# A change to a kernel

A Trainium2 kernel in raw Bass. Each change is traced through the code before it is run; then its result is given, and at the end why.

## The inputs

From the reference program:

~~~python
D_MODEL = 2048
BATCH = 1
SEQ = 256
DEPTH = 1
MIX_WIDTH = D_MODEL
RWKV_HEAD_DIM = 64
RWKV_WIDTH = MIX_WIDTH // 2
RWKV_HEADS = RWKV_WIDTH // RWKV_HEAD_DIM
DECAY_LORA = 64
AAA_LORA = 64
GATE_LORA = 160
DIFF_HEAD_DIM = 64
DIFF_V_DIM = 2 * DIFF_HEAD_DIM
DIFF_WIDTH = MIX_WIDTH // 2
DIFF_HEADS = DIFF_WIDTH // DIFF_V_DIM
DIFF_QK_WIDTH = 2 * DIFF_HEADS * DIFF_HEAD_DIM
Q_BLOCK = 128
ROPE_THETA = 10000.0
D_FF = ((8 * D_MODEL // 3 + 255) // 256) * 256
N_BRANCHES = 2
NORM_EPS = 1e-6
RWKV_GN_EPS = 64e-5
SUBLN_EPS = 1e-5
RWKV_SEG_SIZES = (RWKV_WIDTH, RWKV_WIDTH, RWKV_WIDTH, DECAY_LORA, DECAY_LORA, AAA_LORA, AAA_LORA, GATE_LORA)
RWKV_COLS = sum(RWKV_SEG_SIZES)
DIFF_COLS = 2 * DIFF_QK_WIDTH + DIFF_WIDTH
GATE_COLS = N_BRANCHES * D_MODEL
IN_COLS = RWKV_COLS + DIFF_COLS + GATE_COLS
kernel_name = 'hybrid_rwkv7_diffattn_macaron_encoder'
~~~

The reference program's inputs, by name, type and shape:

~~~text
x: float32 [1, 256, 2048]
ffn1_pre_g: float32 [1, 2048]
ffn1_w_gu: float32 [1, 2048, 11264]
ffn1_w_down: float32 [1, 5632, 2048]
ffn1_post_g: float32 [1, 2048]
mix_pre_g: float32 [1, 2048]
w_in: float32 [1, 2048, 10656]
mu_prev: float32 [1, 3488]
mu_next: float32 [1, 3488]
w0: float32 [1, 2, 1024]
w_up: float32 [1, 2, 64, 1024]
a0: float32 [1, 2, 1024]
a_up: float32 [1, 2, 64, 1024]
g_up: float32 [1, 160, 1024]
k_k: float32 [1, 1024]
k_a: float32 [1, 1024]
r_k: float32 [1, 16, 64]
gn_w: float32 [1, 1024]
gn_b: float32 [1, 1024]
lambda_q1: float32 [1, 64]
lambda_k1: float32 [1, 64]
lambda_q2: float32 [1, 64]
lambda_k2: float32 [1, 64]
subln_g: float32 [1, 128]
w_branch_a: float32 [1, 1024, 2048]
w_branch_b: float32 [1, 1024, 2048]
w_out: float32 [1, 2048, 2048]
mix_post_g: float32 [1, 2048]
ffn2_pre_g: float32 [1, 2048]
ffn2_w_gu: float32 [1, 2048, 11264]
ffn2_w_down: float32 [1, 5632, 2048]
ffn2_post_g: float32 [1, 2048]
~~~

## The kernel

This version passes the check below. Parts that the changes do not touch are left out, as marked.

~~~python
import math
from contextlib import ExitStack
import numpy as np
import concourse.bass as bass
from concourse import mybir
F32 = mybir.dt.float32
F32R = mybir.dt.float32r
ALU = mybir.AluOpType
ACT = mybir.ActivationFunctionType
AX = mybir.AxisListType
P = 128
D = 2048
# ... lines 13 to 16 left out
CW = 512
RING = 4
# ... lines 19 to 22 left out
NH = 16
RW = 1024
LORA = 64
GLORA = 160
RCOLS = 3 * RW + 4 * LORA + GLORA
DCOLS = 3 * 1024
# ... lines 29 to 34 stand in the diff
SUBLN_EPS = 1e-5
LAM_INIT = 0.8 - 0.6 * math.exp(-0.3 * 0)
DECAY = math.exp(-0.5)
QSLOTS = 1 + NM * 3 * NC_ + 2 * NC_
IN_CHUNKS = (3, 2, 3, 3, 2, 3, 2, 3, 3, 2, 3, 2, 3, 3, 2, 3)
IN_ROPE, IN_HEADS = 4, (2, 2, 0)
assert 6 + sum(IN_CHUNKS) == 48
# ... lines 42 to 68 left out
def layer(nc, a, out):
# ... lines 70 to 85 left out
    class Pass:
        def __init__(self, chunks, slots, unroll, width, source, pairs=2):
            self.n0, self.q0, self.stride = Pass.n, Pass.q, 2 // pairs
            self.chunks, self.slots, self.unroll, self.width, self.source = chunks, slots, unroll, width, source
            self.turns = chunks // unroll
            assert chunks % unroll == 0
            Pass.n += chunks * slots
            Pass.q += chunks * self.stride
            assert self.turns == 1 or (unroll * slots % RING == 0 and unroll % 2 == 0)
        def end(self, i, u):
            return self.n0 + (i * self.unroll + u + 1) * self.slots
# ... lines 97 to 109 left out
        ps = []
# ... lines 111 to 119 left out
    p_gate = Pass(8, 8, 2, CW, lambda i, u, j: rows_cols(wi, 0, j, RCOLS + DCOLS + (2 * i + u) * CW, CW))
# ... lines 121 to 124 left out
    passes = [p for g in ffn1 for p in g] + [p_lora, p_rw, p_dif, p_gate, p_ya, p_yb, p_out] + [p for g in ffn2 for p in g]
    def scratch(name, shape):
        return nc.dram_tensor(name, shape, F32).ap()
    h_dram = scratch("h_dram", (T, D))
    dif_dram = scratch("dif_dram", (T, DCOLS))
    gate_dram = scratch("gate_dram", (T, 2 * D))
    v_dram = scratch("v_dram", (NPAIR, P, T))
    g_dram = scratch("g_dram", (NPAIR, P, T))
# ... lines 133 to 138 stand in the diff
            return ctx.enter_context(nc.semaphore(name))
        def sb(scope, name, shape, dt=F32):
            return scope.enter_context(nc.sbuf_tensor(name, shape, dt))
        ps = ctx.enter_context(nc.psum_tensor("ps", [P, 8, 512], F32))
        kc = sb(ctx, "kc", [P, K_END])
# ... lines 144 to 146 left out
        raw = sb(ctx, "raw", [P, RING, SB, CW])
        whi = sb(ctx, "whi", [P, RING, SB, CW], F32R)
        wlo = sb(ctx, "wlo", [P, RING, SB, CW], F32R)
# ... lines 150 to 153 left out
        def room(*names):
            scope = ExitStack()
            tiles = [sb(scope, *n) for n in names]
            return scope, tiles
        def ffn_room(tag):
            return room(("h" + tag, [P, NT, D]), ("f" + tag, [P, NT, D]),
# ... lines 160 to 164 left out
        s_proj, (proj, ybuf, lgd, gupa, gupb, sqb, s16, selt1, _, vst, gst) = room(
# ... lines 166 to 170 left out
        s_q, (q, beta, pend) = room(("q", [P, QSLOTS, C]), ("beta", [P, NM, T]), ("pend", [P, NM, NC_]))
        s_rk, (rr, kr, kkn, wup, aup, lwa) = room(
            ("rr", [P, NPAIR, T]), ("kr", [P, NPAIR, T]), ("kkn", [P, NPAIR, T]),
            ("wup", [P, RW]), ("aup", [P, RW]), ("lwa", [P, 2, T]))
        bst, vb1 = (q[:, QSLOTS - 8 + 4 * i:QSLOTS - 4 + 4 * i, :].rearrange("p c t -> p (c t)") for i in range(2))
        s_e, (dst_a, tz, ie, eie, ld, aa, kd, kds, nst) = room(
            ("dst_a", [P, 2, NT, CW]), ("tz", [P, 2, T]), ("ie", [P, 2, T]), ("eie", [P, 3, T]), ("ld", [P, T]), ("aa", [P, T]), ("kd", [P, T]),
# ... lines 178 to 189 stand in the diff
        s_qkv, (qk, va, mg) = room(("qk", [P, NT, 2 * RW]), ("va", [P, NT, RW]), ("mg", [P, D // CW, NT, CW]))
        ra, rb, pa, pb = (mg[:, i, :, :].rearrange("p t c -> p (t c)") for i in range(4))
        s_n, (selt2, bo, gg, osq, o16) = room(
            ("selt2", [NH, NPAIR * P]), ("bo", [P, NPAIR, T]), ("gg", [P, NPAIR, T]), ("osq", [P, 2, T]), ("o16", [NH, 4, T]))
        s_n.close()
        s_t, (qt_, kt_, lamv, lamb, mx, su, pex, am, amt, ov, oj, os_, gbuf, mt) = room(
# ... lines 196 to 204 left out
        landed = [sem(f"landed{s}") for s in range(RING)]
        hi_ready = sem("hi_ready")
        lo_ready = sem("lo_ready")
        slots_used = sem("slots_used")
        pair_free = [sem("pair_free0"), sem("pair_free1")]
        act_link, dve_link, pool_link = sem("act_link"), sem("dve_link"), sem("pool_link")
        id_in, c_in, g1_in, vr_in, par_in = (sem(n) for n in ("id_in", "c_in", "g1_in", "vr_in", "par_in"))
        x_in = [sem(f"x_in{c}") for c in range(D // CW)]
        vr_zero, vec_t, vec_copied, vec_ready = (sem(n) for n in ("vr_zero", "vec_t", "vec_copied", "vec_ready"))
        ss_ready, ms_ready, rstd_ready = (sem(n) for n in ("ss_ready", "ms_ready", "rstd_ready"))
        fs_ready, fg_ready = sem("fs_ready"), sem("fg_ready")
        ut_done, ut_hi, ut_lo = sem("ut_done"), sem("ut_hi"), sem("ut_lo")
        hm_t, ht_hi, ht_lo = sem("hm_t"), sem("ht_hi"), sem("ht_lo")
        gain_in, h_ready, h_saved, h_back, out_done = (sem(n) for n in ("gain_in", "h_ready", "h_saved", "h_back", "out_done"))
        st_out = [sem("st_out0"), sem("st_out1")]
        sh_t, sh_y, shifted, v_out0, v_out1 = (sem(n) for n in ("sh_t", "sh_y", "shifted", "v_out0", "v_out1"))
        lora_act, gd_ready = sem("lora_act"), sem("gd_ready")
        kk_raw, kk_sq, kk_sum, kk_max, kk_sqrt, kk_rec, kk_bc, kk_ready = (
            sem(n) for n in ("kk_raw", "kk_sq", "kk_sum", "kk_max", "kk_sqrt", "kk_rec", "kk_bc", "kk_ready"))
        g_mm, g_st = sem("g_mm"), sem("g_st")
        g_out = [sem("g_out0"), sem("g_out1")]
# ... lines 226 to 233 stand in the diff
                             "gh_mm", "gh_ready"))
        s_mm, s_ready, o_mm, o_ready = sem("s_mm"), sem("s_ready"), sem("o_mm"), sem("o_ready")
        gn_sum, gn_mean, gn_bc, gn_cent, gn_sq, gn_var, gn_varv, gn_sqrt, gn_rec, gn_bc2, gn_in, ya_y, ya_hi, ya_lo = (
            sem(n) for n in ("gn_sum", "gn_mean", "gn_bc", "gn_cent", "gn_sq", "gn_var", "gn_varv", "gn_sqrt",
                             "gn_rec", "gn_bc2", "gn_in", "ya_y", "ya_hi", "ya_lo"))
        at_in, lam_sum, lam_exp, roped, qt_mm, qt_ready = (
            sem(n) for n in ("at_in", "lam_sum", "lam_exp", "roped", "qt_mm", "qt_ready"))
        sc_mm, mx_ready, ex_p, am_ready, am_t, amt_ready, pv_mm, pv_sq, pv_ms, pv_rs, yb_ready, yb_t, yb_hi, yb_lo = (
            sem(n) for n in ("sc_mm", "mx_ready", "ex_p", "am_ready", "am_t", "amt_ready", "pv_mm", "pv_sq", "pv_ms",
                             "pv_rs", "yb_ready", "yb_t", "yb_hi", "yb_lo"))
        vr_ready, ik_ready = sem("vr_ready"), sem("ik_ready")
        k_in, k_roped = sem("k_in"), sem("k_roped")
        gt_in = [sem("gt_in0"), sem("gt_in1")]
        mg_ready = sem("mg_ready")
        SS = {e: slice(6 * e, 6 * e + 2) for e in range(6)}
        MS = {e: slice(6 * e + 2, 6 * e + 4) for e in range(6)}
        RS = {e: slice(6 * e + 4, 6 * e + 6) for e in range(6)}
        HALF = slice(40, 48)
        QS = slice(48, 56)
        def slot_of(p, u, j):
            return (p.n0 + u * p.slots + j) % RING
        def walk(eng, p, slot, hooks=(), carried=(), skip=0):
            def turn(i, first):
                for k in range(p.unroll * p.slots):
                    if not (first and k < skip):
                        slot(p.n0 + i * (p.unroll * p.slots) + k, i, k // p.slots, k % p.slots)
                    for at, fn in carried if first else ():
                        if at == k:
                            fn()
                    for at, lag, fn in hooks:
                        if at == k and not (first and lag):
                            fn(i - lag)
            turn(0, True)
            if p.turns > 1:
                with eng.Fori(1, p.turns) as i:
                    turn(i, False)
            return [(at, (lambda fn=fn: fn(p.turns - 1))) for at, lag, fn in hooks if lag]
        LEAD = RING - 1
        def in_steps(p, slot, hooks, then, skip=0):
            for n in range(p.chunks * p.slots):
                i, k = divmod(n, p.unroll * p.slots)
                if n >= skip:
                    slot(p.n0 + n, i, k // p.slots, k % p.slots)
                for at, lag, fn in hooks:
                    if at == k and i >= lag:
                        fn(i - lag)
                yield
            for fn in then:
                fn()
                yield
        W_IN = [(p, i, u) for p in (p_lora, p_rw, p_dif) for i in range(p.turns) for u in range(p.unroll)]
        def chunk_steps(chunks, slot, out, then, skip=0):
            late, n = None, 0
            for p, i, u in chunks:
                for j in range(p.slots):
                    if n >= skip:
                        slot(p)(p.n0 + (i * p.unroll + u) * p.slots + j, i, u, j)
# ... lines 291 to 295 left out
            for k, fn in enumerate(then):
                fn()
# ... lines 298 to 300 left out
        def filler(steps):
            def fill(k):
                for _ in range(k):
                    next(steps, None)
            return fill
        def each_chunk(p, fn):
            if p.unroll == 1:
                return [(3, 1, lambda i: fn(i, 0))]
            return [(3, 1, lambda i: fn(i, 1)), (p.slots + 3, 0, lambda i: fn(i, 0))]
# ... lines 310 to 320 left out
        def _(sp):
            for p in passes:
                def load(n, i, u, j, p=p):
                    s = slot_of(p, u, j)
                    if not (isinstance(n, int) and n < RING):
                        sp.wait_ge(lo_ready, n - RING + 1)
# ... lines 327 to 334 left out
        def rope(engine, x_, t, a_, b_, done, before, queue):
# ... lines 336 to 342 left out
            engine.tensor_tensor(xv[:, :, 1, :], av[:, :, 1, :], bv[:, :, 1, :], ALU.add).then_inc(done, 1)
            queue.wait_ge(done, 2 * before + 2)
        @block.scalar
        def _(act):
            links = [0]
            def link(ins):
                links[0] += 1
                ins.then_inc(act_link, 1)
                act.wait_ge(act_link, links[0])
            def split_hi(p):
                def slot(n, i, u, j):
                    s = slot_of(p, u, j)
                    k = p.n0 + u * p.slots + j
                    act.wait_ge(landed[s], i * (16 * p.unroll * p.slots // RING) + 16 * (k // RING + 1))
                    if not (isinstance(n, int) and n < RING):
                        act.wait_ge(slots_used, n - RING + 1)
                    nc.scalar.activation(whi[:, s, :, 0:p.width], raw[:, s, :, 0:p.width], ACT.Copy).then_inc(hi_ready, 1)
                return slot
# ... lines 361 to 371 left out
            def blocks_hi(e, col, k0, k1):
                for k in range(k0, k1):
                    act.wait_ge(ut_done, ut_base(e) + k + 1)
                    bank = ps[:, 4 + k % 4, 0:T]
                    if col is None:
                        nc.scalar.activation(uhi[:, k, :], bank, ACT.Copy).then_inc(ut_hi, 1)
# ... lines 378 to 386 left out
            def chunk_squares(p, nth, F):
                def fn(i, u):
                    c = 2 * i + u
                    act.wait_ge(pair_free[p.pair(u)], p.uses(i, u) + 1)
                    if not (isinstance(c, int) and 4 * nth + c == 0):
                        act.wait_ge(fs_ready, 4 * nth + c)
                    for t in range(NT):
                        last = nc.scalar.activation(F[4][:, t, :], F[1][:, t, bass.ds(c * CW, CW)], ACT.Square,
                                                    accum_out=sm[:, bass.ds(QS.start + 4 * t + c, 1)])
                    last.then_inc(fs_ready, 1)
                return fn
            def feed_forward(w, F, groups, e, following, beside):
                h, f, hthi, htlo, sg, hm, gain = F
                def group(g, gu, dn, carried):
                    f0, f1 = FF_GROUPS[g]
                    fb = w * FFC + f0
                    def silu(i):
                        if not (isinstance(i, int) and gu.uses(i, 1) == 0):
                            act.wait_ge(pair_free[gu.pair(1)], gu.uses(i, 1))
                        act.wait_ge(slots_used, gu.end(i, 0))
# ... lines 407 to 410 left out
                    def h_hi(i):
                        for b in range(2):
                            act.wait_ge(hm_t, 2 * (fb + i) + b + 1)
                            nc.scalar.activation(hthi[:, bass.ds(4 * i + 2 * b, 2), :],
                                                 ps[:, 4 + b, :].rearrange("p (k t) -> p k t", k=2),
                                                 ACT.Copy).then_inc(ht_hi, 1)
                    carried = walk(act, gu, split_hi(gu), [(9, 1, h_hi), (11, 0, silu)], carried,
                                   skip=RING if g == 0 else 0)
                    carried = walk(act, dn, split_hi(dn), each_chunk(dn, chunk_squares(dn, 2 * w, F)) if g else [], carried)
                    return carried
                carried = beside + pre_norm(2 * w, e, F)
                for g, (gu, dn) in enumerate(groups):
                    carried = group(g, gu, dn, carried)
# ... lines 424 to 436 left out
            nc.scalar.activation(vec[:, R_F1:R_F1 + 16], ps[:, 7, 0:16], ACT.Copy).then_inc(vec_copied, 1)
# ... lines 438 to 443 left out
            def vectors_in_place():
                act.wait_ge(vec_t, 2)
                nc.scalar.activation(vec[:, R_MIX:256], ps[:, 4, R_MIX:256], ACT.Copy).then_inc(vec_copied, 1)
# ... lines 447 to 452 left out
            def to_proj(p):
                def fn(i, u):
                    act.wait_ge(slots_used, p.end(i, u))
                    c0 = (RW_COLS[u] if p is p_rw else 6) * CW
                    for t in range(NT):
                        last = nc.scalar.activation(proj[:, t, c0:c0 + p.width],
                                                    ps[:, 2 * p.pair(u) + t, 0:p.width], ACT.Identity, scale=rstd(2, t))
                    last.then_inc(pair_free[p.pair(u)], 1)
                return fn
            def to_stage(p, tile, func, before):
                def fn(i, u):
                    act.wait_ge(slots_used, p.end(i, u))
                    b = p.pair(u)
                    if not (isinstance(i, int) and i + before == 0):
                        act.wait_ge(st_out[b], 16 * i + 16 * before)
                    for t in range(NT):
                        last = nc.scalar.activation(tile[:, b, t, :], ps[:, 2 * b + t, :], func, scale=rstd(2, t))
                    last.then_inc(pair_free[b], 1)
                return fn
# ... lines 472 to 486 left out
            def shift_block(n):
# ... lines 488 to 491 left out
                nc.scalar.activation(ybuf[0:w, n % 2, 1:T + 1], ps[0:w, 4 + n % 2, 0:T], ACT.Copy)
# ... lines 493 to 504 left out
            def store_g(b):
# ... lines 506 to 508 left out
                nc.scalar.activation(gst[:, b % 2, :], ps[:, 6 + b % 2, 0:T], ACT.Copy).then_inc(g_st, 1)
# ... lines 510 to 533 left out
            def stage_out(m):
                act.wait_ge(n_st, m + 1)
                for h in range(2):
                    act.dma_start(n_out_dst[h, m], nst[C * h:C * (h + 1), m % 2, :, :]).then_inc(n_out[m % 2], 16)
            for m in range(NM):
# ... lines 539 to 549 left out
                    act.wait_ge(ra_ready, 2 * m)
                nc.scalar.activation(eie[:, 0:2, :], ie[:, :, :], ACT.Exp)
                nc.scalar.activation(eie[:, 2, :], ie[:, 0, :], ACT.Exp, scale=-1.0).then_inc(ex_out, 1)
                fill(IN_CHUNKS[m])
                if m >= 2:
                    stage_out(m - 2)
# ... lines 556 to 566 stand in the diff
                act.wait_ge(vt_mm, m + 1)
                if m >= 2:
                    act.wait_ge(o_mm, m - 1)
                nc.scalar.activation(sv[C:P, m % 2, :, :], ps[C:P, 2, :].rearrange("p (c v) -> p c v", c=NC_),
                                     ACT.Copy).then_inc(vt_ready, 1)
            def minus_w(m):
                act.wait_ge(w_mm, m + 1)
                nc.scalar.activation(wt[:, m % 2, :, :], ps[:, 3, :].rearrange("p (c v) -> p c v", c=NC_),
                                     ACT.Copy, scale=-1.0).then_inc(w_ready, 1)
            minus_w(0)
            values(0)
            for m in range(NM):
                if m + 1 < NM:
                    minus_w(m + 1)
                    values(m + 1)
                for c in range(NC_ - 1):
                    act.wait_ge(s_mm, 3 * m + c + 1)
                    nc.scalar.activation(sv[0:C, m % 2, c + 1, :], ps[0:C, 6, 0:2 * C], ACT.Copy).then_inc(s_ready, 1)
# ... lines 585 to 591 left out
            for b in range(NPAIR):
                act.wait_ge(ya_y, b + 1)
                nc.scalar.activation(ythi[:, b, :], oc[:, b, :], ACT.Copy).then_inc(ya_hi, 1)
            first_yb = [lambda k=k: split_hi(p_yb)(p_yb.n0 + k, 0, k // 4, k % 4) for k in range(RING)]
            fill = filler(in_steps(p_ya, split_hi(p_ya), [], first_yb, skip=RING))
# ... lines 597 to 599 left out
            for n in range(16):
                act.wait_ge(qt_mm, n + 1)
                dst = (qt_, kt_)[n // 8][:, n % 8, :]
                nc.scalar.activation(dst, ps[:, 4 + n % 4, 0:T], ACT.Copy).then_inc(qt_ready, 1)
# ... lines 604 to 613 left out
            def maps_out(n):
# ... lines 615 to 618 left out
                nc.scalar.activation(amt[:, v:v + 2, :], ps[:, 4 + n % 2, :].rearrange("p (v t) -> p v t", v=2),
                                     ACT.Copy).then_inc(amt_ready, 1)
# ... lines 621 to 662 left out
            carried = walk(act, p_out, split_hi(p_out), each_chunk(p_out, chunk_squares(p_out, 1, F2)),
# ... lines 664 to 670 left out
        def _(dve):
            links = [0]
            def link(ins):
                links[0] += 1
                ins.then_inc(dve_link, 1)
                dve.wait_ge(dve_link, links[0])
# ... lines 677 to 687 left out
            def pre_norm(nth, e):
                def mean_square():
                    dve.wait_ge(ss_ready, NT * (nth + 1))
                    V.tensor_scalar(sm[:, MS[e]], sm[:, SS[e]], 1.0 / D, EPS, ALU.mult, ALU.add).then_inc(ms_ready, 1)
                return [(9, mean_square), (10, lambda: dve.wait_ge(rstd_ready, e + 1))]
            def times_gain(p, nth, F):
                def fn(i, u):
                    c = 2 * i + u
                    dve.wait_ge(fs_ready, 4 * nth + c + 1)
                    dve.wait_ge(gain_in, 16 * (nth + 1))
                    f = F[1][:, :, bass.ds(c * CW, CW)]
                    V.tensor_tensor(f, f, F[6][:, bass.ds(c * CW, CW)].unsqueeze(1).broadcast_to((P, NT, CW)),
                                    ALU.mult).then_inc(fg_ready, 1)
                return fn
            def gain_hooks(p, nth, F):
                fn = times_gain(p, nth, F)
# ... lines 704 to 723 left out
            def post_norm(e, nth, F, weight):
# ... lines 725 to 727 left out
                V.tensor_scalar(sm[:, MS[e]], sm[:, SS[e]], 1.0 / D / weight ** 2, EPS / weight ** 2,
                                ALU.mult, ALU.add).then_inc(ms_ready, 1)
# ... lines 730 to 732 left out
                def h_chunk(c):
                    for t in range(NT):
                        hc = h[:, t, c * CW:(c + 1) * CW]
                        V.scalar_tensor_tensor(out=hc, in0=f[:, t, c * CW:(c + 1) * CW], scalar=rstd(e, t), in1=hc,
                                               op0=ALU.mult, op1=ALU.add).then_inc(h_ready, 1)
                return h_chunk
            def feed_forward(w, F, groups, e, following, beside):
                h, f, hthi, htlo, sg, hm, gain = F
                def group(g, gu, dn, carried):
                    f0, f1 = FF_GROUPS[g]
                    fb = w * FFC + f0
                    def times_up(i):
                        dve.wait_ge(pair_free[gu.pair(0)], gu.uses(i, 0) + 1)
                        dve.wait_ge(slots_used, gu.end(i, 1))
# ... lines 747 to 757 left out
                    def to_f(i, u):
                        dve.wait_ge(slots_used, dn.end(i, u))
# ... lines 760 to 763 left out
                    carried = walk(dve, gu, split_lo(gu), [(3, 1, times_up), (9, 1, h_lo)], carried,
                                   skip=RING if g == 0 else 0)
                    carried = walk(dve, dn, split_lo(dn), each_chunk(dn, to_f) + (gain_hooks(dn, 2 * w, F) if g else []), carried)
                    return carried
                carried = beside + pre_norm(2 * w, e)
                for g, (gu, dn) in enumerate(groups):
                    carried = group(g, gu, dn, carried)
# ... lines 771 to 809 left out
            def shift_block(n):
# ... lines 811 to 817 left out
                V.scalar_tensor_tensor(out=dst, in0=y[:, 2:T + 2], scalar=vec[0:w, R_MUN + j:R_MUN + j + 1], in1=dst,
                                       op0=ALU.mult, op1=ALU.add).then_inc(shifted, 1)
# ... lines 820 to 822 left out
            for c in range(7):
# ... lines 824 to 826 left out
                for i in range(4 if c < 6 else 0):
                    if c == 0 and i == 1:
                        dve.wait_ge(lora_act, 2)
                        link(V.tensor_scalar(lgd[0:32, 1, :], lgd[0:32, 1, :], 0.5, 0.5, ALU.mult, ALU.add))
                        V.tensor_scalar(lgd[:, 0, :], lgd[:, 0, :], 0.5, 0.5, ALU.mult, ALU.add).then_inc(gd_ready, 1)
# ... lines 832 to 844 left out
            link(V.tensor_copy(q[C:P, 0, :], ident[C:P, C:P]))
            dve.wait_ge(kk_ready, NPAIR)
            def n_evac(m):
                dve.wait_ge(n_mm, m + 1)
                if m >= 2:
                    dve.wait_ge(n_out[m % 2], 32 * (m // 2))
                V.tensor_tensor(nst[:, m % 2, :, :], ps[:, 6 + m % 2, 0:T].rearrange("p (c t) -> p c t", c=NC_),
                                kc[:, K_MN:K_M1].unsqueeze(1).broadcast_to((P, NC_, C)), ALU.mult).then_inc(n_st, 1)
# ... lines 853 to 858 left out
            for m in range(NM):
                b, d = m // 2, m % 2
                sgn = slice(None, None, -1) if d else slice(None)
                r_, k_, kk_ = rr[:, b, sgn], kr[:, b, sgn], kkn[:, b, sgn]
                dve.wait_ge(za_act, m + 1)
                link(V.tensor_scalar(ld[:, :], tz[:, 0, :], -0.5 * DECAY, -0.5 * DECAY, ALU.mult, ALU.add))
                if m:
                    dve.wait_ge(ex_out, m)
                link(V.tensor_tensor_scan(ie[:, 0, :], kc[:, K_RESET:K_COS], ld[:, :], 0.0, ALU.mult, ALU.add))
# ... lines 868 to 870 left out
                link(V.tensor_scalar(kd[:, :], tz[:, 1, :], vecd[:, D_KA + b:D_KA + b + 1], vecd[:, D_KA1 + b:D_KA1 + b + 1],
                                     ALU.mult, ALU.add))
                V.tensor_scalar(aa[:, :], tz[:, 1, :], 0.5, 0.5, ALU.mult, ALU.add).then_inc(aa_ready, 1)
                dve.wait_ge(aa_ready, m + 1)
                link(V.tensor_tensor(kd[:, :], kd[:, :], k_, ALU.mult))
                link(V.tensor_tensor(aa[:, :], aa[:, :], kk_, ALU.mult))
                if d == 0:
                    if b:
                        dve.wait_ge(bon_mm, b)
                    link(V.tensor_copy(kds[:, :], kd[:, :]))
                else:
                    link(V.tensor_tensor(kds[:, :], kds[:, :], kd[:, ::-1], ALU.add))
# ... lines 883 to 890 left out
                V.tensor_copy(pend[:, m, :], ch(eie[:, 0, :])[:, :, C - 1]).then_inc(q_ready, 1)
                if m:
                    n_evac(m - 1)
                if d == 0 and b:
                    bonus(b - 1)
                fill(IN_CHUNKS[m])
# ... lines 897 to 930 stand in the diff
                if m >= 2:
                    dve.wait_ge(gh_mm, 2 * (m - 1))
                at = 1 + 3 * NC_ * NM + NC_ * (m % 2)
                V.tensor_tensor(q[:, at:at + NC_, :], q[:, 0:1, :].broadcast_to((P, NC_, C)),
                                pend[:, m, :].unsqueeze(2).broadcast_to((P, NC_, C)), ALU.mult).then_inc(dd_ready, 1)
            def masked_ab(m):
                for h in range(2):
# ... lines 938 to 940 left out
                    V.tensor_tensor(mb[:, m % 2, 2 * h:2 * h + 2, :],
                                    ps[:, h, :].rearrange("p (c v) -> p c v", c=2),
                                    kc[:, K_M1:K_MG].unsqueeze(1).broadcast_to((P, 2, 4 * C)), ALU.mult).then_inc(ab_ready, 1)
            def masked_gh(m):
                for h in range(2):
# ... lines 946 to 948 left out
                    V.tensor_tensor(gh[:, m % 2, 4 * h:4 * h + 4, :],
                                    ps[:, 4 + h, :].rearrange("p (c v) -> p c v", c=4),
                                    kc[:, K_MG:K_RESET].unsqueeze(1).broadcast_to((P, 4, 2 * C)), ALU.mult).then_inc(gh_ready, 1)
            def to_oc(m):
# ... lines 953 to 955 left out
                if m % 2:
                    V.tensor_tensor(oc[:, b, :], oc[:, b, :], src[:, ::-1], ALU.add).then_inc(o_ready, 1)
# ... lines 958 to 965 left out
            for m in range(NM):
                if m + 2 < NM:
# ... lines 968 to 971 left out
                if m + 1 < NM:
# ... lines 973 to 979 left out
            V.tensor_scalar(o16[:, 1, :], ps[0:NH, 1, 0:T], 1.0 / 64, GN_EPS, ALU.mult, ALU.add).then_inc(gn_varv, 1)
# ... lines 981 to 983 left out
            for b in range(NPAIR):
                dve.wait_ge(gn_bc2, b + 1)
                y = oc[:, b, :]
                link(V.scalar_tensor_tensor(out=y, in0=y, scalar=vec[:, R_GNW + b:R_GNW + b + 1],
                                            in1=ps[:, 4 + b % 4, 0:T], op0=ALU.mult, op1=ALU.mult))
                link(V.scalar_tensor_tensor(out=y, in0=y, scalar=vec[:, R_GNB + b:R_GNB + b + 1], in1=bo[:, b, :],
                                            op0=ALU.add, op1=ALU.add))
# ... lines 991 to 994 left out
            def merge_a(c):
                b = p_ya.pair(0)
                dve.wait_ge(slots_used, p_ya.end(c // 2, c % 2))
# ... lines 998 to 1002 left out
            def merge_b(c):
                b = p_yb.pair(c % 2)
                dve.wait_ge(slots_used, p_yb.end(c // 2, c % 2))
# ... lines 1006 to 1012 left out
                V.tensor_tensor(mg[:, c, :, :], mg[:, c, :, :], mt[:, :, :], ALU.add).then_inc(mg_ready, 1)
# ... lines 1014 to 1051 left out
            def norm_heads(g):
# ... lines 1053 to 1055 left out
                V.tensor_tensor(ov[:, :, :], ps[:, 6, :].rearrange("p (v i) -> p v i", v=4),
                                os_[:, 8:12].unsqueeze(2).broadcast_to((P, 4, P)), ALU.mult).then_inc(yb_ready, 1)
            def head_squares(g):
                dve.wait_ge(pv_sq, g + 1)
                V.tensor_scalar(os_[:, 4:8], os_[:, 0:4], 1.0 / P, SUBLN_EPS, ALU.mult, ALU.add).then_inc(pv_ms, 1)
# ... lines 1061 to 1103 left out
            def out_to_f(i, u):
                dve.wait_ge(slots_used, p_out.end(i, u))
# ... lines 1106 to 1108 left out
            carried = walk(dve, p_out, split_lo(p_out), each_chunk(p_out, out_to_f) + gain_hooks(p_out, 1, F2),
# ... lines 1110 to 1119 left out
        def _(pe):
            mm = nc.tensor.matmul
            def product(p, hi, lo, ready=None):
                def slot(n, i, u, j):
                    s = slot_of(p, u, j)
                    first = isinstance(i, int) and i == 0 and u == 0
# ... lines 1126 to 1139 left out
                    last.then_inc(slots_used, 1)
                return slot
            def from_u(p, e):
                return product(p, lambda u, k: uhi[:, k, :], lambda u, k: ulo[:, k, :],
                               (lambda j: pe.wait_ge(ut_lo, ut_base(e) + SB * (j + 1))) if e is not None else None)
# ... lines 1145 to 1163 left out
            def feed_forward(w, F, groups, e, beside):
                h, f, hthi, htlo, sg, hm, gain = F
                def group(g, gu, dn, carried):
# ... lines 1167 to 1183 left out
                    carried = walk(pe, gu, from_u(gu, e if g == 0 else None), [(3, 1, turn_h)], carried)
                    carried = walk(pe, dn, product(dn, lambda u, k: hthi[:, k, :], lambda u, k: htlo[:, k, :], h_ready_),
                                   [], carried)
                    return carried
                carried = beside
                for g, (gu, dn) in enumerate(groups):
                    carried = group(g, gu, dn, carried)
# ... lines 1191 to 1220 left out
            def kk_sums(b):
                pe.wait_ge(kk_sq, b + 1)
                mm(ps[0:NH, 6, 0:T], kc[:, K_SEL + NH * b:K_SEL + NH * (b + 1)], sqb[:, b % 4, :],
                   start=(b == 0), stop=(b == NPAIR - 1)).then_inc(kk_sum, 1)
            def kk_spread(b):
                if b >= 2:
                    pe.wait_ge(kk_ready, b - 1)
                mm(ps[:, 6 + b % 2, 0:T], selt1[:, b * P:(b + 1) * P], s16[:, 0, :], start=True, stop=True).then_inc(kk_bc, 1)
            def g_product(b):
# ... lines 1230 to 1232 left out
                mm(o, gupa[:, b * P:(b + 1) * P], lgd[:, 0, :], start=True, stop=False)
                mm(o, gupb[:, b * P:(b + 1) * P], lgd[0:32, 1, :], start=False, stop=True).then_inc(g_mm, 1)
# ... lines 1235 to 1258 left out
            def low_rank(m):
# ... lines 1260 to 1262 left out
                rows = slice(LORA * d, LORA * (d + 1))
                sgn = slice(None, None, -1) if d else slice(None)
                mm(ps[:, 4 + m % 2, 0:T], wup[rows, b * P:(b + 1) * P], lwa[rows, 0, sgn], start=True, stop=True)
                mm(ps[:, 4 + m % 2, T:2 * T], aup[rows, b * P:(b + 1) * P], lwa[rows, 1, sgn],
                   start=True, stop=True).then_inc(za_mm, 1)
            def n_products(m):
                pe.wait_ge(q_ready, m + 1)
                pe.wait_ge(ra_ready, 2 * m + 2)
                if m >= 2:
                    pe.wait_ge(n_st, m - 1)
# ... lines 1273 to 1276 left out
                for c in range(NC_):
                    for h in range(2):
                        r = slice(C * h, C * (h + 1))
                        last = mm(ps[r, 6 + m % 2, c * C:(c + 1) * C], beta[r, m, c * C:(c + 1) * C],
                                  q[r, 1 + 3 * (NC_ * m + c) + 2, :], start=True, stop=True)
                last.then_inc(n_mm, 1)
# ... lines 1283 to 1287 left out
            for m in range(NM):
                fill(IN_CHUNKS[m])
                n_products(m)
                if m % 2:
                    b = m // 2
                    pe.wait_ge(bon_in, b + 1)
                    pe.wait_ge(n_st, m)
# ... lines 1295 to 1302 stand in the diff
                if c == 0:
                    pe.wait_ge(dd_ready, m + 1)
                    if m:
                        pe.wait_ge(ab_ready, 2 * m)
                at = 1 + 3 * (NC_ * m + c)
                dd = 1 + 3 * NC_ * NM + NC_ * (m % 2) + c
                for h in range(2):
                    r = slice(C * h, C * (h + 1))
                    o = ps[r, c // 2, (c % 2) * 4 * C:(c % 2 + 1) * 4 * C]
                    mm(o[:, 0:2 * C], beta[r, m, c * C:(c + 1) * C], q[r, at:dd + 1:dd - at, :], start=True, stop=True)
                    last = mm(o[:, 2 * C:4 * C], q[r, at + 2, :], q[r, 0:at + 2:at + 1, :], start=True, stop=True)
                if c % 2:
                    last.then_inc(ab_mm, 1)
            def values_t(m):
# ... lines 1317 to 1324 left out
                for c in range(NC_):
                    last = mm(ps[C:P, 2, c * P:(c + 1) * P], vt[:, c * C:(c + 1) * C], ident, start=True, stop=True)
                last.then_inc(vt_mm, 1)
            def w_products(m):
# ... lines 1329 to 1331 left out
                for c in range(NC_):
                    for h in range(2):
                        r = slice(C * h, C * (h + 1))
                        last = mm(ps[r, 3, c * P:(c + 1) * P], zs[r, NC_ * m + c, :], mb[r, m % 2, c, 2 * C:4 * C],
                                  start=True, stop=True)
                last.then_inc(w_mm, 1)
            def gh_products(m):
# ... lines 1339 to 1342 left out
                for c in range(NC_):
                    at = 1 + 3 * (NC_ * m + c)
                    dd = 1 + 3 * NC_ * NM + NC_ * (m % 2) + c
                    for h in range(2):
                        r = slice(C * h, C * (h + 1))
                        o = ps[:, 4 + h, c * P:(c + 1) * P]
                        mm(o, wt[r, m % 2, c, :], mb[r, m % 2, c, 0:2 * C], start=True, stop=False)
                        last = mm(o, ik[r, c, :], q[r, at:dd + 1:dd - at, :], start=False, stop=True)
                        if c == NC_ - 1:
                            last.then_inc(gh_mm, 1)
            def recur(m, c):
# ... lines 1354 to 1361 left out
                if c < NC_ - 1:
                    for h in range(2):
                        last = mm(ps[0:C, 6, h * C:(h + 1) * C], gh[:, m % 2, NC_ * h + c, C:2 * C],
                                  sv[:, m % 2, c, h * C:(h + 1) * C], start=True, stop=True)
                    last.then_inc(s_mm, 1)
                for h in range(2):
                    last = mm(ps[C * h:C * (h + 1), 7, c * C:(c + 1) * C], sv[:, m % 2, c, h * C:(h + 1) * C],
                              gh[:, m % 2, NC_ * h + c, 0:C], start=True, stop=True)
# ... lines 1370 to 1378 left out
            for m in range(NM):
                if m + 1 < NM:
# ... lines 1381 to 1388 left out
            pe.wait_ge(ab_ready, 2 * NM)
            pe.wait_ge(o_ready, NM)
# ... lines 1391 to 1396 left out
            for b in range(NPAIR):
                if b >= 4:
                    pe.wait_ge(gn_cent, b - 3)
                mm(ps[:, 4 + b % 4, 0:T], selt2[:, b * P:(b + 1) * P], o16[:, 0, :], start=True, stop=True).then_inc(gn_bc, 1)
# ... lines 1401 to 1405 left out
            for b in range(NPAIR):
                if b >= 4:
                    pe.wait_ge(ya_y, b - 3)
                mm(ps[:, 4 + b % 4, 0:T], selt2[:, b * P:(b + 1) * P], o16[:, 3, :], start=True, stop=True).then_inc(gn_bc2, 1)
# ... lines 1410 to 1490 left out
        def _(pool):
            links = [0]
            G = nc.gpsimd
            def link(ins):
                links[0] += 1
                ins.then_inc(pool_link, 1)
                pool.wait_ge(pool_link, links[0])
# ... lines 1498 to 1502 left out
            link(G.memset(sm[:, HALF], -0.5))
# ... lines 1504 to 1523 left out
            def stores():
                for n in range(p_dif.chunks * p_dif.slots):
                    if n and n % p_dif.slots == 0:
                        store_chunk(n // p_dif.slots - 1)
                    yield
            fill = filler(stores())
# ... lines 1530 to 1545 left out
            for m in range(NM):
# ... lines 1547 to 1551 left out
                sgn = slice(None, None, -1) if d else slice(None)
# ... lines 1553 to 1559 left out
                    pool.wait_ge(bon_st, b)
                    pool.dma_start(bonus_dram[b - 1], bst[:, :]).then_inc(bon_out, 16)
                fill(IN_CHUNKS[m])
            store_chunk(p_dif.chunks - 1)
            pool.wait_ge(bon_st, NPAIR)
            pool.dma_start(bonus_dram[NPAIR - 1], bst[:, :]).then_inc(bon_out, 16)
# ... lines 1566 to 1572 stand in the diff
                    b = p_gate.pair(c % 2)
# ... lines 1574 to 1589 stand in the diff
                at = 1 + 3 * NC_ * m
                G.tensor_copy(ik[:, :, C:2 * C], q[:, at:at + 3 * NC_, :].rearrange("p (c w) t -> p c w t", w=3)[:, :, 1, :]).then_inc(ik_ready, 1)
            link(G.tensor_copy(ik[:, :, 0:C], q[:, 0:1, :].broadcast_to((P, NC_, C))))
            kappas(0)
            for b in range(NPAIR):
                if b:
# ... lines 1596 to 1605 left out
            kappas(NM - 1)
            pool.wait_ge(gh_mm, 2 * NM)
# ... lines 1608 to 1620 left out
            def load_gate(w, c):
                if w and c >= 2:
                    pool.wait_ge(mg_ready, c - 1)
                elif w or c >= 2:
# ... lines 1625 to 1639 left out
            pool.wait_ge(slots_used, p_yb.end(1, 1))
# ... lines 1641 to 1665 left out
~~~

## The check

Each version is built for the chip and then run in the instruction-level simulator with its race detector on. The run must end, and the outputs must be finite and agree with the reference within bounds. A version can fail by a data race, a semaphore race, a deadlock, NaN or inf, wrong values, a read of memory that it has not written, or a refusal by the build. The simulator fills memory that was never written with NaN and refuses most reads of bytes that still belong to an earlier tile. The race detector takes semaphore waits and drains, with what follows from them, as order. Queue order serves between TensorE's matmuls and transposes, except in the row-tile case below; on another engine it does not order a compute instruction's write after an earlier compute instruction's read, whatever the distance. It also counts as data races, when nothing orders them, two engines on one PSUM bank and 32-partition quadrant, reads included; two matmuls from different row tiles of one tiling mode into one bank and quadrant; and two Pool instructions in which different Q7 cores both read or both write the same 16 partitions, the cores being counted from each operand's start partition. A wait on an engine's compute instruction covers its earlier compute instructions. Most reads of SBUF or PSUM bytes last written under another tensor's name are refused, padding included.

## Change 1, to the kernel above

~~~diff
--- before.py
+++ after.py
@@ -29,6 +29,7 @@
 NBLK = -(-RCOLS // P)
 C = 64
 NC_ = T // C
+HC = C // 2
 NM = 2 * NPAIR
 EPS = 1e-6
 GN_EPS = 64e-5
@@ -133,6 +134,7 @@
     bonus_dram = scratch("bonus_dram", (NPAIR, P, T))
     n_dram = scratch("n_dram", (2, NM, NC_, C, C))
     z_dram = scratch("z_dram", (2, NM, NC_, C, C))
+    z1t_dram = scratch("z1t_dram", (2, NM, NC_, HC, HC))
     ctx = ExitStack()
     with ctx:
         def sem(name):
@@ -178,12 +180,14 @@
             ("kds", [P, T]), ("nst", [P, 2, NC_, C]))
         s_e.close()
         s_rk.close()
-        s_z, (z, zt, _, gst_g) = room(("z", [P, C, C]), ("zt", [P, 32 * 32]), ("z_gap", [P, 24 * 256]),
+        s_z, (z, zt, _, gst_g) = room(("z", [P, C + 1, C]), ("zt", [P, HC * HC]), ("z_gap", [P, 24 * 256]),
                                       ("gst_g", [P, 2, NT, CW]))
         s_z.close()
         s_r, (zs, vb, vrev, mb, wt, gh, sv, ik, oc) = room(
             ("zs", [P, NM * NC_, C]), ("vb", [P, T]), ("vrev", [P, T]), ("mb", [P, 2, NC_, 4 * C]),
             ("wt", [P, 2, NC_, 2 * C]), ("gh", [P, 2, 2 * NC_, 2 * C]), ("sv", [P, 2, NC_, 2 * C]), ("ik", [P, NC_, 2 * C]), ("oc", [P, NPAIR, T]))
+        z1t = mb[:, :, :, :].rearrange("p a c (e t) -> p (a c e) t", t=HC)
+        vz = gh[:, :, :, :].rearrange("p a c (e t) -> p (a c e) t", t=HC)
         s_r.close()
         s_q.close()
         s_y, (ythi, ytlo) = room(("ythi", [P, 16, T], F32R), ("ytlo", [P, 16, T], F32R))
@@ -226,8 +230,15 @@
         za_mm, za_act, ex_in, ex_out, aa_ready, ra_ready, q_ready = (
             sem(n) for n in ("za_mm", "za_act", "ex_in", "ex_out", "aa_ready", "ra_ready", "q_ready"))
         bon_in, bon_mm, bon_st, bon_out, v1_in = (sem(n) for n in ("bon_in", "bon_mm", "bon_st", "bon_out", "v1_in"))
-        n_mm, n_st, z_in, z_done, z_out, zs_in = (sem(n) for n in ("n_mm", "n_st", "z_in", "z_done", "z_out", "zs_in"))
+        n_mm, n_st, z_in, z_done, z_out = (sem(n) for n in ("n_mm", "n_st", "z_in", "z_done", "z_out"))
         n_out = [sem("n_out0"), sem("n_out1")]
+        z1t_out, z1t_in, vz_mm, vz_ready, z12_mm, z12_ready = (
+            sem(n) for n in ("z1t_out", "z1t_in", "vz_mm", "vz_ready", "z12_mm", "z12_ready"))
+        ZG = 4
+        zs_in = [sem(f"zs_in{g}") for g in range(ZG)]
+        PER_ZG = NM * NC_ // ZG
+        GATE_SLOTS = p_gate.chunks * p_gate.slots
+        Z_FIRST, Z_LAST, ZS_AT, VZ_AT, Z12_AT, ZG_STEP = 8, 30, 36, 42, 44, 3
         vb_in = sem("vb_in")
         sv_zero, dd_ready, vt_mm, vt_ready, ab_mm, ab_ready, w_mm, w_ready, gh_mm, gh_ready = (
             sem(n) for n in ("sv_zero", "dd_ready", "vt_mm", "vt_ready", "ab_mm", "ab_ready", "w_mm", "w_ready",
@@ -556,11 +567,33 @@
             stage_out(NM - 2)
             stage_out(NM - 1)
             fill(1)
-            carried = walk(act, p_gate, split_hi(p_gate), each_chunk(p_gate, to_stage(p_gate, gst_g, ACT.Sigmoid, 3)), (), skip=RING)
-            for _, fn in carried:
-                fn()
+            def vz_out(g):
+                act.wait_ge(vz_mm, g + 1)
+                for h in range(2):
+                    r = slice(C * h + HC, C * (h + 1))
+                    last = nc.scalar.activation(vz[r, PER_ZG * g:PER_ZG * (g + 1), :],
+                                                ps[r, 4 + g % 2, :].rearrange("p (j t) -> p j t", t=HC), ACT.Copy)
+                last.then_inc(vz_ready, 1)
+            def z12_out(g):
+                act.wait_ge(z12_mm, g + 1)
+                for h in range(2):
+                    r = slice(C * h, C * h + HC)
+                    last = nc.scalar.activation(zs[r, PER_ZG * g:PER_ZG * (g + 1), HC:C],
+                                                ps[r, 6 + g % 2, :].rearrange("p (j t) -> p j t", t=HC), ACT.Copy)
+                last.then_inc(z12_ready, 1)
+            gate_out = to_stage(p_gate, gst_g, ACT.Sigmoid, 3)
+            fill = filler(in_steps(p_gate, split_hi(p_gate), each_chunk(p_gate, gate_out), [], skip=RING))
+            for k in range(GATE_SLOTS):
+                fill(1)
+                for g in range(ZG):
+                    if k == VZ_AT + ZG_STEP * g + RING:
+                        vz_out(g)
+                    if k == Z12_AT + ZG_STEP * g + RING:
+                        z12_out(g)
+            gate_out(p_gate.turns - 1, 1)
             ahead(p_ya)
-            act.wait_ge(zs_in, 32)
+            for g in range(ZG):
+                act.wait_ge(zs_in[g], 32)
             for b in range(2):
                 act.wait_ge(st_out[b], 16 * 7)
             def values(m):
@@ -897,34 +930,36 @@
             n_evac(NM - 1)
             bonus(NPAIR - 1)
             fill(1)
-            ones = z[:, :, :].rearrange("p c t -> p (c t)")[:, 0:C * C:C + 1]
-            def steps_before(k):
-                first, last = 8, slots - 9
-                return min(max(k - first, 0) * (C - 1) // (last - first), C - 1)
+            ones = z[:, 0:C, :].rearrange("p c t -> p (c t)")[:, 0:C * C:C + 1]
+            zd = z[:, :, :].rearrange("p c t -> p (c t)").rearrange("p (k x) -> p k x", k=2)[:, :, 0:HC * C].rearrange(
+                "p k (c t) -> p k c t", t=C)[:, :, :, 0:HC]
+            STEP_WORK = [120 + 2 * s * (HC - 1 - s) for s in range(HC)]
+            def steps_by(k):
+                share = min(max(k - Z_FIRST, 0) / (Z_LAST - Z_FIRST), 1)
+                return next(i for i in range(HC + 1) if sum(STEP_WORK[:i]) >= share * sum(STEP_WORK) - 1)
             def step(s):
+                n = HC - 1 - s
                 if s == 0:
                     dve.wait_ge(z_in, 16)
                     link(V.memset(ones, 1.0))
-                    return
-                if s >= C - 1:
-                    return
-                n = C - 1 - s
-                prod = zt[:, 0:s * n].rearrange("p (c t) -> p c t", c=s)
-                rest = z[:, 0:s, s + 1:C]
-                link(V.tensor_tensor(prod, z[:, 0:s, s:s + 1].broadcast_to((P, s, n)),
-                                     z[:, s:s + 1, s + 1:C].broadcast_to((P, s, n)), ALU.mult))
-                if s == C - 2:
-                    V.tensor_tensor(rest, rest, prod, ALU.add).then_inc(z_done, 1)
+                elif n:
+                    prod = zt[:, 0:2 * s * n].rearrange("p (k c t) -> p k c t", k=2, c=s)
+                    rest = zd[:, :, 0:s, s + 1:HC]
+                    link(V.tensor_tensor(prod, zd[:, :, 0:s, s:s + 1].broadcast_to((P, 2, s, n)),
+                                         zd[:, :, s:s + 1, s + 1:HC].broadcast_to((P, 2, s, n)), ALU.mult))
+                    link(V.tensor_tensor(rest, rest, prod, ALU.add))
                 else:
-                    link(V.tensor_tensor(rest, rest, prod, ALU.add))
+                    V.tensor_copy(zt[:, :].rearrange("p (t c) -> p t c", c=HC),
+                                  z[:, 0:HC, 0:HC].rearrange("p c t -> p t c")).then_inc(z_done, 1)
             slots = p_gate.chunks * p_gate.slots
             for k in range(slots):
                 if k >= RING:
                     split_lo(p_gate)(p_gate.n0 + k, 0, k // p_gate.slots, k % p_gate.slots)
-                for s in range(steps_before(k), steps_before(k + 1)):
+                for s in range(steps_by(k), steps_by(k + 1)):
                     step(s)
             ahead(p_ya)
-            dve.wait_ge(zs_in, 32)
+            for g in range(ZG):
+                dve.wait_ge(zs_in[g], 32)
             V.memset(sv[0:C, 0, 0, :], 0.0)
             V.memset(sv[0:C, 1, 0, :], 0.0).then_inc(sv_zero, 1)
             def ends(m):
@@ -1295,8 +1330,36 @@
                     mm(ps[:, 6, T:2 * T], headsum[:, :], kds[:, :], start=True, stop=True).then_inc(bon_mm, 1)
                 if m + 2 < NM:
                     low_rank(m + 2)
-            walk(pe, p_gate, from_u(p_gate, None))
-            pe.wait_ge(zs_in, 32)
+            def vz_products(g):
+                if g == 0:
+                    pe.wait_ge(n_st, NM)
+                    pe.wait_ge(z1t_in, 32)
+                pe.wait_ge(zs_in[g], 32)
+                if g >= 2:
+                    pe.wait_ge(vz_ready, g - 1)
+                for j in range(PER_ZG):
+                    for h in range(2):
+                        a_, b_, mc = slice(C * h, C * h + HC), slice(C * h + HC, C * (h + 1)), PER_ZG * g + j
+                        last = mm(ps[b_, 4 + g % 2, j * HC:(j + 1) * HC], zs[a_, mc, HC:C], z1t[a_, mc, :], start=True, stop=True)
+                last.then_inc(vz_mm, 1)
+            def z12_products(g):
+                pe.wait_ge(vz_ready, g + 1)
+                if g >= 2:
+                    pe.wait_ge(z12_ready, g - 1)
+                for j in range(PER_ZG):
+                    for h in range(2):
+                        a_, b_, mc = slice(C * h, C * h + HC), slice(C * h + HC, C * (h + 1)), PER_ZG * g + j
+                        last = mm(ps[a_, 6 + g % 2, j * HC:(j + 1) * HC], vz[b_, mc, :], zs[b_, mc, HC:C], start=True, stop=True)
+                last.then_inc(z12_mm, 1)
+            fill = filler(in_steps(p_gate, from_u(p_gate, None), [], []))
+            for k in range(GATE_SLOTS):
+                fill(1)
+                for g in range(ZG):
+                    if k == VZ_AT + ZG_STEP * g:
+                        vz_products(g)
+                    if k == Z12_AT + ZG_STEP * g:
+                        z12_products(g)
+            pe.wait_ge(z12_ready, ZG)
             for b in range(2):
                 pe.wait_ge(pair_free[b], (p_gate.q0 + 8 - b + 1) // 2)
             def alpha_beta(m, c):
@@ -1566,7 +1629,7 @@
             pool.wait_ge(n_out[0], 32 * (NM // 2))
             pool.wait_ge(n_out[1], 32 * (NM // 2))
             pool.wait_ge(bon_out, 16 * NPAIR)
-            pool.dma_start(z[:, :, :].rearrange("p c t -> p (c t)"),
+            pool.dma_start(z[:, 0:C, :].rearrange("p c t -> p (c t)"),
                            n_dram.rearrange("h m c s t -> (h m c) (s t)")).then_inc(z_in, 16)
             def store_gates(chunks):
                 for c in chunks:
@@ -1574,16 +1637,27 @@
                     pool.wait_ge(pair_free[b], p_gate.uses(c // 2, c % 2) + 1)
                     pool.dma_start(gate_dram[:, c * CW:(c + 1) * CW].rearrange("(t p) n -> p t n", p=P),
                                    gst_g[:, b, :, :]).then_inc(st_out[b], 16)
-            store_gates(range(6))
+            store_gates(range(3))
             pool.wait_ge(z_done, 1)
             pool.dma_start(z_dram.rearrange("h m c s t -> (h m c) (s t)"),
-                           z[:, :, :].rearrange("p c t -> p (c t)")).then_inc(z_out, 16)
+                           z[:, 0:C, :].rearrange("p c t -> p (c t)")).then_inc(z_out, 16)
+            pool.dma_start(z1t_dram.rearrange("h m c s t -> (h m c) (s t)"), zt[:, :]).then_inc(z1t_out, 16)
+            store_gates([3])
+            pool.wait_ge(z1t_out, 16)
+            for h in range(2):
+                pool.dma_start(z1t[C * h:C * h + HC, :, :], z1t_dram[h].rearrange("m c s t -> s (m c) t")).then_inc(z1t_in, 16)
             pool.wait_ge(z_out, 16)
-            for h in range(2):
-                pool.dma_start(zs[C * h:C * (h + 1), :, :],
-                               z_dram[h].rearrange("m c s t -> s (m c) t")).then_inc(zs_in, 16)
-            store_gates(range(6, 8))
-            pool.wait_ge(zs_in, 32)
+            for g in range(ZG):
+                pool.wait_ge(slots_used, p_gate.n0 + ZS_AT + ZG_STEP * g)
+                ms = slice(NM // ZG * g, NM // ZG * (g + 1))
+                for h in range(2):
+                    pool.dma_start(zs[C * h:C * (h + 1), PER_ZG * g:PER_ZG * (g + 1), :],
+                                   z_dram[h, ms].rearrange("m c s t -> s (m c) t")).then_inc(zs_in[g], 16)
+                if g == 1:
+                    store_gates([4])
+            store_gates(range(5, 8))
+            for g in range(ZG):
+                pool.wait_ge(zs_in[g], 32)
             def kappas(m):
                 if m:
                     pool.wait_ge(gh_mm, 2 * m)
~~~

### Trace

1. The hunks, in order.
- HC=32 is added.
- DRAM scratch z1t_dram (2,16,4,32,32) is added.
- z grows to [P,65,64]; zt keeps 1024 elements. Views z1t (of mb) and vz (of gh) are added.
- zs_in becomes four semaphores. z1t_out, z1t_in, vz_mm, vz_ready, z12_mm and z12_ready are added, with slot constants.
- ACT: the gate walk becomes a stepped filler with vz_out and z12_out, reading banks 4 to 7 and writing vz and zs.
- DVE: the 63-step inverse becomes a 31-step inverse of two diagonal blocks, plus a transposed copy to zt.
- PE: vz_products and z12_products are placed inside the gate pass.
- Pool: the load of z is sliced; z1t goes through DRAM; zs is loaded in four groups; the gate stores are reordered.

2. Are the views of z right? The flat row has 65*64=4160 elements, so k=2 gives x=2080=32*64+32. Block 1 starts at z[32,32], and its last element is 2080+31*64+31=4095. Row 64 is never touched. `ones` has 64 elements, 0,65,...,4095. Both diagonal blocks are covered exactly.

3. Does the DVE loop finish and order itself? STEP_WORK has 32 entries. At k=8 the share is 0 and steps_by gives 0; at k=30 it is 1, and only i=32 reaches total-1, since the last entry is 120. Hence step 0 is emitted at k=8 and step 31 at k=29. Step 1 has n=30 and zt[:,0:60]; step 15 has n=16 and 480 elements; step 30 has n=1. Each product and add goes through `link`, so the product reads landed data and zt is not overwritten under its reader. Step 31 follows a linked add and carries z_done. Operands have three free dimensions, matching the three 3-D patterns the Trainium skill names for this instruction.

4. Is the algebra right? The old recursion inverts a unit upper matrix. With N12 left in z[0:32,32:64], Z12=Z11·N12·Z22. zt is stored (t c), so z1t[t,mc,c]=Z11[c,t]. vz: `zs[a_, mc, HC:C]` as lhsT gives out[t',c]=sum N12[s,t']Z11[c,s], the transpose of Z11·N12, on b_. z12: lhsT vz[b_], rhs Z22 on b_, gives out[c,t] on a_, copied to zs[a_,...,HC:C]. Lower-left zeros arrive from z, as before. Values agree.

5. View shapes. mb: 2*4*(256/32)=64 by 32. gh: 2*8*(128/32)=64 by 32. z1t partitions read (0-31, 64-95) are those loaded; vz partitions read (32-63, 96-127) are those ACT writes. Both stay under the names mb and gh.

6. Overlays, with offsets from the common base in bytes. z 0-16640, zt 16640-20736, gst_g 45312-53504. zs 0-16384, mb 18432-26624, gh 30720-38912. zt overlaps mb: the z1t load follows `pool.wait_ge(z1t_out, 16)`. zs overlaps z: it follows `pool.wait_ge(z_out, 16)`, and z_done covers DVE's reads. Of the s_rk/s_e tiles, gh lies over aup, lwa and part of dst_a (34816-43008). aup and lwa are last read by PE before the gate. dst_a's DMA reads end before ACT's chunk 0 and chunk 1 stages, which wait `st_out[b]` at 48, at steps 11 and 19; the first vz_out is at 46.

7. gst_g now ends 256 bytes into kds (53248-54272). kds is last read by the bonus matmul, which precedes the gate products in PE's order. ACT writes gst_g after slots_used of a gate chunk, whose increment covers the earlier matmul. DVE's kds writes precede that matmul through bon_in, whose increment is in lines left out; the old code needs that order too.

8. PSUM. One group writes 16*32=512 columns, a whole bank. vz takes banks 4/5, quadrants 1 and 3, from row tiles 0 and 64; z12 takes banks 6/7, quadrants 0 and 2, from row tiles 32 and 96. Do different row tiles meet in one bank and quadrant? For h=0 and h=1 the quadrants differ. Earlier bank users: ACT's za reads precede DVE's work via za_act; DVE's n_evac and bonus precede z_done, which leads to zs_in[0]. Reuse at g=2 waits vz_ready>=1 and z12_ready>=1. Gate products use banks 0-3. Each matmul is a single start/stop group. Afterwards `pe.wait_ge(z12_ready, ZG)` covers both the ACT reads and the zs writes.

9. Operand legality: K=M=32 starts at 0/32/64/96. The Trainium skill's TensorE page lists those starts as row and column tile positions. Whether the builder's own matmul call restricts 96 is not printed. ACT handles 32 partitions from 32 and 96, in quadrant multiples.

10. Deadlock? ACT step k waits slots_used n0+k-3. Group 0: PE does slot 42, then vz(0). ACT's step 46 needs 43 slots, which are done, so vz_out(0) comes after vz_mm 1 is reachable. PE's z12(0) at 44 needs vz_ready 1 from ACT 46, which needs nothing past slot 42. z12_out(0) at 48 needs 45 slots: satisfied. Group 1: PE 45/47, ACT 49/51. At ACT 51 the stage of chunk 5 needs 48 slots; slot 47 is emitted before z12(1), which needs only ACT 49. Group 3: PE 51/53, ACT 55/57, with 52 and 54 slots needed. No cycle.

11. Pool in that chain: it waits z_done after chunks 0-2 (ACT steps 11, 19, 27), then stores chunk 3 (ACT 35, end n0+32). zs group 0 waits n0+36, before PE blocks at 42. Chunk 4 leaves ACT at step 43 and is stored after zs group 1. ACT's chunk 6 at step 59 needs that store; chunk 5 at 51 needs chunks 1 and 3 stored. PE's vz(2) at 48 needs zs_in[2], behind chunk 4 only. Closed at each.

12. Counts: every zs_in[g] has two DMAs, 32; z1t_in has 32. The dropped carried function is replaced by `gate_out(p_gate.turns - 1, 1)`. st_out ends at 16*(3+4)=112, the value waited. For later users, mb and gh are overwritten by DVE only after ab_mm and gh_mm, which follow PE's reads. The z1t and zs loads name each byte once.

13. Weighing: no fault was followed to a failure. The riskiest new access is ACT's vz write into gh over dst_a; it is closed by the st_out waits at 48 in the first two gate stages. The remaining doubt is the 96-partition matmul operands at build. The forecast is a pass.

Verdict before the run: it passes the check (chance of passing: 71 in 100).

### Result

The version passed the check. It also gave the right result on a Trainium2 chip.

## Why change 1 passed

A near version failed with a semaphore race:

~~~text
SemaphoreRace: PE (I-12439) waits for semaphore $179 zs_in >= 32, which can be met by Pool (I-17721) (incremented it to 16), Pool (I-17722) (incremented it to 32) and also by Pool (I-17724) (incremented it to 48), Pool (I-17725) (incremented it to 64): on hardware the wait may pass after either.
~~~

From that version to this one:

~~~diff
--- before.py
+++ after.py
@@ -231,9 +231,10 @@
             sem(n) for n in ("za_mm", "za_act", "ex_in", "ex_out", "aa_ready", "ra_ready", "q_ready"))
         bon_in, bon_mm, bon_st, bon_out, v1_in = (sem(n) for n in ("bon_in", "bon_mm", "bon_st", "bon_out", "v1_in"))
-        n_mm, n_st, z_in, z_done, z_out, zs_in = (sem(n) for n in ("n_mm", "n_st", "z_in", "z_done", "z_out", "zs_in"))
+        n_mm, n_st, z_in, z_done, z_out = (sem(n) for n in ("n_mm", "n_st", "z_in", "z_done", "z_out"))
         n_out = [sem("n_out0"), sem("n_out1")]
         z1t_out, z1t_in, vz_mm, vz_ready, z12_mm, z12_ready = (
             sem(n) for n in ("z1t_out", "z1t_in", "vz_mm", "vz_ready", "z12_mm", "z12_ready"))
         ZG = 4
+        zs_in = [sem(f"zs_in{g}") for g in range(ZG)]
         PER_ZG = NM * NC_ // ZG
         GATE_SLOTS = p_gate.chunks * p_gate.slots
@@ -592,5 +593,6 @@
             gate_out(p_gate.turns - 1, 1)
             ahead(p_ya)
-            act.wait_ge(zs_in, 32 * ZG)
+            for g in range(ZG):
+                act.wait_ge(zs_in[g], 32)
             for b in range(2):
                 act.wait_ge(st_out[b], 16 * 7)
@@ -957,5 +959,6 @@
                     step(s)
             ahead(p_ya)
-            dve.wait_ge(zs_in, 32 * ZG)
+            for g in range(ZG):
+                dve.wait_ge(zs_in[g], 32)
             V.memset(sv[0:C, 0, 0, :], 0.0)
             V.memset(sv[0:C, 1, 0, :], 0.0).then_inc(sv_zero, 1)
@@ -1332,5 +1335,5 @@
                     pe.wait_ge(n_st, NM)
                     pe.wait_ge(z1t_in, 32)
-                pe.wait_ge(zs_in, 32 * (g + 1))
+                pe.wait_ge(zs_in[g], 32)
                 if g >= 2:
                     pe.wait_ge(vz_ready, g - 1)
@@ -1650,9 +1653,10 @@
                 for h in range(2):
                     pool.dma_start(zs[C * h:C * (h + 1), PER_ZG * g:PER_ZG * (g + 1), :],
-                                   z_dram[h, ms].rearrange("m c s t -> s (m c) t")).then_inc(zs_in, 16)
+                                   z_dram[h, ms].rearrange("m c s t -> s (m c) t")).then_inc(zs_in[g], 16)
                 if g == 1:
                     store_gates([4])
             store_gates(range(5, 8))
-            pool.wait_ge(zs_in, 32 * ZG)
+            for g in range(ZG):
+                pool.wait_ge(zs_in[g], 32)
             def kappas(m):
                 if m:
~~~

The easiest place to break was the grouped `zs` load. Pool issues two DMAs for each of four groups. Between groups it waits on `slots_used`, which says nothing about the previous group's data. Group 1 may be issued once `p_gate.n0 + 39` slots are used, while PE reaches `vz_products(0)` only after slot 42, so both groups can be in flight at that wait.

The near version counted all of them on one semaphore. Its message shows PE waiting for `zs_in >= 32`, met by I-17721 and I-17722 (16, 32) and also by I-17724 and I-17725 (48, 64). Here `zs_in = [sem(f"zs_in{g}") for g in range(ZG)]`, `pe.wait_ge(zs_in[g], 32)` and `.then_inc(zs_in[g], 16)` leave exactly two increments of 16 that can meet each wait.

The rule comes from the message and from the Trainium skill's DMA page: a DMA's engines finish independently, so a later DMA's increments can fill an earlier count, and each slot in flight needs its own semaphore. The near version on a chip is not run, but by that page its `zs` read could be stale.

The trace in hindsight. Step 12 held the deciding count, "every zs_in[g] has two DMAs, 32", and it recounts correctly. It did not say why the groups may not share a semaphore, and step 13 named the `gh` over `dst_a` write as riskiest instead, so the near version's danger was only partly closed.

Steps 10 and 11 recount correctly: slots 42, 45, 48 and 51 for `vz_products`, and chunk stages at 43, 51 and 59. Step 7 rested on a left-out line for `bon_in` and said so; step 12's claim on `ab_mm` and `gh_mm` also leans on left-out lines. Step 9's doubt about operands at partition 96 is settled by the build, and the chip run shows the right result.

To carry over. When one DMA load is split into groups that are consumed separately, check whether a later group's increments are ordered neither after an earlier group's wait nor after the increments that wait counts; if so, a wait for only part of a shared semaphore's total is unsafe: give each group its own semaphore, counted to its full total, or add one of those orders.
